# A change to a kernel

A Trainium2 kernel in raw Bass. Each change is traced through the code before it is run; then its result is given, and at the end why.

## The inputs

From the reference program:

~~~python
D_MODEL = 1024
BATCH = 1
SEQ = 512
DEPTH = 2
CHUNK = 64
Q_BLOCK = 128
ROPE_THETA = 10000.0
NORM_EPS = 1e-6
A_HEADS = 4
A_QK_DIM = 64
A_V_DIM = 2 * A_QK_DIM
B_HEADS = 8
B_Q_RANK = 256
B_KV_RANK = 128
B_NOPE_DIM = 64
B_ROPE_DIM = 32
B_V_DIM = 64
C_HEADS = 16
C_HEAD_DIM = 64
C_WIDTH = C_HEADS * C_HEAD_DIM
A_Q_COLS = A_HEADS * 2 * A_QK_DIM
A_V_COLS = A_HEADS * A_V_DIM
AB_IN_SPLITS = (A_Q_COLS, A_Q_COLS, A_V_COLS, B_Q_RANK, B_KV_RANK, B_ROPE_DIM)
AB_IN_DIM = sum(AB_IN_SPLITS)
AB_OUT_DIM = A_HEADS * A_V_DIM + B_HEADS * B_V_DIM
D_FF = ((8 * D_MODEL // 3 + 255) // 256) * 256
N_EVEN = (DEPTH + 1) // 2
N_ODD = DEPTH // 2
kernel_name = "hybrid_diff_mla_stickbreak_trunk"
_drawn_inputs = setup_inputs
def setup_inputs(seed: int = 0) -> dict:
    key = jax.random.key(seed)
    keys = list(jax.random.split(key, 32))
    def dense(shape, fan_in):
        return jax.random.normal(keys.pop(), shape, jnp.float32) * fan_in ** -0.5
    def gain(shape):
        return 1.0 + 0.02 * jax.random.normal(keys.pop(), shape, jnp.float32)
    return {
        "x": jax.random.normal(keys.pop(), (BATCH, SEQ, D_MODEL), jnp.float32),
        "norm_mix": gain((DEPTH, D_MODEL)),
        "norm_ffn": gain((DEPTH, D_MODEL)),
        "ab_w_in": dense((N_EVEN, D_MODEL, AB_IN_DIM), D_MODEL),
        "a_q_norm": gain((N_EVEN, A_QK_DIM)),
        "a_k_norm": gain((N_EVEN, A_QK_DIM)),
        "a_lambda": 0.1 * jax.random.normal(keys.pop(), (N_EVEN, 4, A_QK_DIM), jnp.float32),
        "a_out_norm": gain((N_EVEN, A_V_DIM)),
        "b_q_a_norm": gain((N_EVEN, B_Q_RANK)),
        "b_w_q_b": dense((N_EVEN, B_Q_RANK, B_HEADS * (B_NOPE_DIM + B_ROPE_DIM)), B_Q_RANK),
        "b_kv_a_norm": gain((N_EVEN, B_KV_RANK)),
        "b_w_kv_b": dense((N_EVEN, B_KV_RANK, B_HEADS * (B_NOPE_DIM + B_V_DIM)), B_KV_RANK),
        "b_q_nope_norm": gain((N_EVEN, B_NOPE_DIM)),
        "b_q_rope_norm": gain((N_EVEN, B_ROPE_DIM)),
        "b_k_nope_norm": gain((N_EVEN, B_NOPE_DIM)),
        "b_k_rope_norm": gain((N_EVEN, B_ROPE_DIM)),
        "ab_w_out": dense((N_EVEN, AB_OUT_DIM, D_MODEL), AB_OUT_DIM),
        "c_w_in": dense((N_ODD, D_MODEL, 3 * C_WIDTH), D_MODEL),
        "c_w_out": dense((N_ODD, C_WIDTH, D_MODEL), C_WIDTH),
        "ffn_w_gate": dense((DEPTH, D_MODEL, D_FF), D_MODEL),
        "ffn_w_up": dense((DEPTH, D_MODEL, D_FF), D_MODEL),
        "ffn_w_down": dense((DEPTH, D_FF, D_MODEL), D_FF),
    }
def setup_inputs(seed=0):
    import zlib
    import numpy as np
    out = dict(_drawn_inputs(seed))
    spreads = {}
    factors = {'norm_ffn': 3.15,
     'a_q_norm': 4.466,
     'a_k_norm': 5.018,
     'a_out_norm': 4.832,
     'b_q_a_norm': 8.0,
     'b_kv_a_norm': 8.0,
     'b_q_nope_norm': 8.0,
     'b_q_rope_norm': 8.0,
     'b_k_nope_norm': 8.0,
     'b_k_rope_norm': 8.0}
    for name, (base, spread) in spreads.items():
        noise = np.random.default_rng([zlib.crc32(name.encode()), seed]).standard_normal(out[name].shape)
        drawn = base * np.exp(spread * noise) if base else spread * noise
        out[name] = jnp.asarray(drawn.astype(out[name].dtype))
    for name, factor in factors.items():
        out[name] = (out[name] * factor).astype(out[name].dtype)
    return out
~~~

## The kernel

This version passes the check below. Parts that the changes do not touch are left out, as marked.

~~~python
import math
import numpy as np
import concourse.bass as bass
from concourse import mybir
F32 = mybir.dt.float32
F32R = mybir.dt.float32r
ALU = mybir.AluOpType
ACT = mybir.ActivationFunctionType
AX = mybir.AxisListType.X
P = 128
D = 1024
SEQ = 512
KT = D // P
NB = SEQ // P
CHUNK = 64
EPS = 1e-6
THETA = 10000.0
BIG = -1e30
A_HEADS, A_DIM = 4, 64
B_HEADS, B_NOPE, B_ROPE, B_V = 8, 64, 32, 64
B_QK = B_NOPE + B_ROPE
# ... lines 22 to 27 left out
WSLOTS = 3
W_IN = KT * P
W_DOWN = HALF_F * P
# ... lines 31 to 47 left out
MATS = ["ident", "ones"]
# ... lines 49 to 51 left out
T_M = 0
# ... lines 53 to 59 left out
Z_O = 320
# ... lines 61 to 69 left out
T_L0 = 484
# ... lines 71 to 91 left out
def trunk(nc, xt, w_ab, w_in, w_down, mats, masks_a, masks_c, tabs, rows, vecs, out):
    cursor = [nc.sbuf_base]
    def place(name, shape, dt, at=None):
        size = 4 * int(np.prod(shape[1:]))
        off = cursor[0] if at is None else at
        off = (off + 31) // 32 * 32
        t = nc.alloc_sbuf_tensor_at(name, list(shape), dt, offset=off)
        if at is None:
            cursor[0] = off + size
        return t, off + size
    def pair(name, shape, at=None):
        a, end = place(name + "_hi", shape, F32R, at)
        b, end = place(name + "_lo", shape, F32R, None if at is None else end)
        return (a, b), end
    x, _ = place("x", [P, KT, SEQ], F32)
    wraw, _ = place("wraw", [P, WSLOTS, W_DOWN], F32)
# ... lines 108 to 114 stand in the diff
    r0 = cursor[0]
    rstd, _ = place("rstd", [P, SEQ], F32)
    r0 = (r0 + 31) // 32 * 32
    h0 = cursor[0]
    (hhi, hlo), _ = pair("h", [P, KT, SEQ])
    phase0 = cursor[0]
    (mhi, mlo), _ = pair("mixed", [P, KT, SEQ])
    qb, _ = place("qb", [P, B_HEADS, NB, B_QK], F32)
    kb, _ = place("kb", [P, B_HEADS, NB, B_NOPE], F32)
    vb0 = cursor[0]
    vb, _ = place("vb", [P, NB, B_HEADS, 2 * B_V], F32R)
    pt0 = cursor[0]
# ... lines 127 to 134 stand in the diff
    tbk, _ = place("tbk", [P, NB, 2 * B_ROPE], F32)
    t2, _ = place("t2", [P, 2 * NB * 2 * A_DIM], F32)
    assert cursor[0] <= nc.sbuf_usable_end, cursor[0]
    half = 4 * KT * SEQ
    q0 = phase0 + 2 * half
    assert vb0 == phase0 + 2 * half + 4 * B_HEADS * NB * (B_QK + B_NOPE)
    latn, end = place("latn", [P, NB, LAT], F32, at=phase0 + half // 2)
    assert end <= phase0 + half - 4 * 2 * NB * B_ROPE
    t2b, _ = place("t2b", [P, 2 * NB * B_ROPE], F32, at=phase0 + half - 4 * 2 * NB * B_ROPE)
    lat_sq, end = place("lat_sq", [P, NB, LAT], F32, at=phase0 + half)
    bk_sq, end = place("bk_sq", [P, 2, 4 * B_NOPE], F32, at=phase0 + half + half // 2)
    pj_sq, end = place("pj_sq", [P, 2, SEQ], F32, at=phase0 + 2 * half - 2 * 4 * SEQ)
# ... lines 147 to 153 stand in the diff
    assert end <= bq0
    bo, end = place("bo", [P, SEQ], F32, at=r0)
    krs, end = place("krs", [P, NB, B_ROPE], F32, at=r0)
    krpad, end = place("krpad", [P, NB, B_QK], F32, at=end)
    assert end <= r0 + 4 * SEQ
    qa, _ = place("qa", [P, 2, NB, 4 * A_DIM], F32, at=phase0)
    ka, _ = place("ka", [P, 2, NB, 4 * A_DIM], F32, at=phase0 + half)
    vsize = 4 * NB * 2 * P
    kb0 = q0 + 4 * B_HEADS * NB * B_QK
# ... lines 163 to 171 stand in the diff
    sqn, end = place("sqn", [P, 4, SEQ], F32, at=vb0)
    ssum, _ = place("ssum", [P, SEQ], F32, at=end)
    zeros = ptlo
    f_of = (pair("f0", [P, HALF_F, SEQ], at=phase0)[0], pair("f1", [P, HALF_F, SEQ], at=phase0)[0])
    end = phase0 + 2 * 4 * HALF_F * SEQ
    fy, end = place("fy", [P, SEQ], F32, at=end)
    fs, end = place("fs", [P, SEQ], F32, at=end)
    fu, end = place("fu", [P, SEQ], F32, at=end)
    fa, end = place("fa", [P, SEQ], F32, at=end)
    assert end <= vb0
    c0 = phase0 + 2 * 4 * KT * SEQ
    (cqhi, cqlo), end = pair("cq", [P, 2, SEQ], at=c0)
    ck, end = place("ck", [P, 2, SEQ], F32R, at=end)
    cv, end = place("cv", [P, NB, 2, P], F32R, at=end)
    cyq, end = place("cyq", [P, SEQ], F32, at=end)
    cyk, end = place("cyk", [P, SEQ], F32, at=end)
    cyv, end = place("cyv", [P, SEQ], F32, at=end)
    cmats, end = place("cmats", [P, 2, P], F32R, at=end)
    csmask, end = place("csmask", [P, 2, 256], F32R, at=end)
    (cz0, cz0lo), end = pair("cs0", [P, TWS], at=end)
    (cz1, cz1lo), end = pair("cs1", [P, TWS], at=end)
    cshi, cslo = (cz0, cz1), (cz0lo, cz1lo)
    ca0, end = place("ca0", [P, TWS], F32, at=end)
    ca1, end = place("ca1", [P, TWS], F32, at=end)
    ca = (ca0, ca1)
    cs, end = place("cs", [P, TWS], F32, at=end)
    co, _ = place("co", [P, SEQ], F32, at=end)
    assert end + 4 * SEQ <= nc.sbuf_usable_end, end
    crawm, end = place("crawm", [P, 768], F32, at=end - 4 * TWS)
    bank = [nc.alloc_psum_tensor(f"bank{i}", [P, SEQ], F32) for i in range(8)]
    sems = {}
    def S(name):
        if name not in sems:
            sems[name] = nc.alloc_semaphore(name)
        return sems[name]
    def wait(eng, name, value):
        if not isinstance(value, int) or value > 0:
            eng.wait_ge(S(name), value)
    M = {n: mat[:, i, :] for i, n in enumerate(MATS)}
    def v(col, n=1, rows=P):
# ... lines 212 to 224 left out
    def load_chunk(sp, g, s, src, width, at=0):
        wait(sp, "w_lo", g - (WSLOTS - 1))
        sp.dma_start(wraw[:, s, at:at + width], src).then_inc(S(f"w_in{s}"), 16)
    def split_hi(act, g, s, use, width=W_IN, at=0):
        act.wait_ge(S(f"w_in{s}"), 16 * use)
        wait(act, "chunk_done", g - (WSLOTS - 1))
        nc.scalar.activation(whi[:, s, at:at + width], wraw[:, s, at:at + width], ACT.Copy).then_inc(S("w_hi"), 1)
# ... lines 232 to 236 left out
    def split_lo(pool, g, s, width, at=0):
# ... lines 238 to 280 left out
    def rs_sum_pe(sources, cols, nh, b):
        for i in range(NB):
            for n, (src, rows) in enumerate(sources):
                last = nc.tensor.matmul(bank[b][:, i * nh:(i + 1) * nh], src[0:rows, i * P:(i + 1) * P],
                                        cols[0:rows, :], start=(n == 0), stop=(n == len(sources) - 1))
        last.then_inc(S("rs_sum"), 1)
# ... lines 287 to 290 left out
    def rs_act(act, name, n):
        r = ROOT[name]
        m, y = tiny[:, T_M:T_M + n], tiny[:, T_Y:T_Y + n]
        act.wait_ge(S("rs_mean"), r + 1)
        nc.scalar.activation(y, m, ACT.Ln).then_inc(S("rs_ln"), 1)
        act.wait_ge(S("rs_ln"), r + 1)
        nc.scalar.activation(y, y, ACT.Exp, scale=-0.5).then_inc(S("rs_exp"), 1)
    def rs_newton_dve(dve, name, n, at):
        r = ROOT[name]
        m, y, a = (tiny[:, t:t + n] for t in (T_M, T_Y, T_A))
        n_before = 2 * (r if r < ROOT["b0"] else r - len(POOL_ROOTS))
        dve.wait_ge(S("rs_exp"), r + 1)
        wait(dve, "rs_root", r)
        nc.vector.scalar_tensor_tensor(a, m, -0.5, y, ALU.mult, ALU.mult).then_inc(S("rs_step"), 1)
        dve.wait_ge(S("rs_step"), n_before + 1)
        nc.vector.tensor_tensor(a, a, y, ALU.mult).then_inc(S("rs_step"), 1)
        dve.wait_ge(S("rs_step"), n_before + 2)
        nc.vector.scalar_tensor_tensor(tiny[:, at:at + n], a, 1.5, y, ALU.add, ALU.mult).then_inc(S("rs_root"), 1)
# ... lines 309 to 321 left out
    def rs_spread_pe(pe, name, b):
        pe.wait_ge(S("rs_root"), ROOT[name] + 1)
        for i in range(NB):
            z = tiny[:, Z_O + i:Z_O + i + 1]
            last = nc.tensor.matmul(bank[b][:, i * P:(i + 1) * P], z.broadcast_to([P, P]), M["ident"], start=True,
                                    stop=True)
        last.then_inc(S("rs_spread"), 1)
# ... lines 329 to 522 left out
    OUT, TRQ, TRK = 5, 3, 4
# ... lines 524 to 527 left out
    def col(t, n=1):
        return tiny[:, t:t + n]
# ... lines 530 to 607 left out
    def lat_lo_dve(dve, k):
        dve.wait_ge(S("l_hi"), k + 1)
        hi, lo = lat_parts(k)
        nc.vector.scalar_tensor_tensor(lo, bank[LAT_BANK[k]][:], v(LAT_V[k]), hi, ALU.mult,
                                       ALU.subtract).then_inc(S("l_lo"), 1)
    def rope_kr_dve(dve):
# ... lines 614 to 623 left out
        nc.vector.tensor_tensor(o, krs[:], tbk[:, :, 0:B_ROPE], ALU.mult).then_inc(S("kr_c"), 1)
# ... lines 625 to 632 left out
    def kr_hi_act(act):
        act.wait_ge(S("kr_t"), 1)
        r = slice(B_NOPE, B_QK)
        nc.scalar.activation(bkhi[r, :], bank[LAT_BANK[0]][r, :], ACT.Copy).then_inc(S("kr_hi"), 1)
    def kr_lo_dve(dve):
        dve.wait_ge(S("kr_hi"), 1)
        r = slice(B_NOPE, B_QK)
        nc.vector.tensor_tensor(bklo[r, :], bank[LAT_BANK[0]][r, :], bkhi[r, :], ALU.subtract).then_inc(S("kr_lo"), 1)
# ... lines 641 to 647 left out
    def bq_pe(pe, hf, i):
# ... lines 649 to 660 left out
        last.then_inc(S("bq" if i < NB - 1 else "chunk_done"), 1)
    def bkv_pe(pe, hf, i):
# ... lines 663 to 668 left out
        o, c, w = bank[KV_BANK[n % 3]][:, 0:BKV_N], slice(i * P, (i + 1) * P), slice(token_at(g), token_at(g) + BKV_N)
# ... lines 670 to 672 left out
                         stop=True).then_inc(S("bkv" if i < NB - 1 else "chunk_done"), 1)
    def bq_act(act, hf, i):
        n = NB * hf + i
# ... lines 676 to 682 stand in the diff
            act.wait_ge(S("bq_sum"), n - 1)
        nc.scalar.activation(bq_sq[:, i % 2, :], bank[i % 2][:, 0:BQ_N], ACT.Square).then_inc(S("bq_sq"), 1)
    def bq_dve(dve, hf, i):
# ... lines 686 to 688 left out
        nc.vector.reduce_sum(tiny[:, T_BS + 48 * hf + 32 + i:T_BS + 48 * hf + 48:NB], y[:, :, B_NOPE:B_QK], AX).then_inc(S("bq_sum"), 1)
# ... lines 690 to 697 left out
    def bkv_dve(dve, hf, i):
# ... lines 699 to 704 left out
        nc.vector.tensor_tensor(vb[:, i, heads, B_V:2 * B_V], b[:, 256:512].rearrange("p (h n) -> p h n", h=4),
                                vb[:, i, heads, 0:B_V], ALU.subtract).then_inc(S("bv_lo"), 1)
# ... lines 707 to 716 left out
    def b_pair_pool(pool, pr):
# ... lines 718 to 721 left out
        wait(pool, "b_rope", 4 * pr)
# ... lines 723 to 731 left out
        nc.gpsimd.tensor_tensor(t[:, :, :, 0:s], q[:, :, :, c + s:B_QK], tab(B_ROPE, s), ALU.mult).then_inc(S("b_rope"), 1)
# ... lines 733 to 735 left out
        nc.gpsimd.tensor_tensor(q[:, :, :, c:B_QK], q[:, :, :, c:B_QK], tab(0, B_ROPE), ALU.mult).then_inc(S("b_rope"), 1)
        pool.wait_ge(S("b_rope"), 4 * pr + 3)
        nc.gpsimd.tensor_tensor(q[:, :, :, c:B_QK], q[:, :, :, c:B_QK], t, ALU.add).then_inc(S("b_rope"), 1)
        pool.wait_ge(S("b_rope"), 4 * pr + 4)
        nc.gpsimd.tensor_tensor(flat(qb, c, B_QK), flat(qb, c, B_QK), root(32, B_ROPE), ALU.mult).then_inc(S("b_qk"), 1)
# ... lines 741 to 749 left out
    def pj_pe(pe, p, c, i):
# ... lines 751 to 759 left out
        for k in range(4):
# ... lines 761 to 763 left out
            nc.tensor.matmul(o, tok(hlo, 4 * c + k, i), whi[:, slot(g), w], start=False, stop=False,
                             skip_group_check=True)
# ... lines 766 to 785 left out
    def qk_rope_pool(pool, p):
# ... lines 787 to 793 left out
        wait(pool, "pj_add", p)
        nc.gpsimd.tensor_tensor(u[:, :, :, 0:s], o[:, :, :, s:2 * s], of(A_DIM, s), ALU.mult).then_inc(S("pj_t"), 1)
        nc.gpsimd.tensor_tensor(u[:, :, :, s:2 * s], o[:, :, :, 0:s], of(A_DIM + s, s), ALU.mult).then_inc(S("pj_t"), 1)
        pool.wait_ge(S("pj_t"), 3 * p + 2)
        nc.gpsimd.tensor_tensor(o, o, of(0, A_DIM), ALU.mult).then_inc(S("pj_t"), 1)
        pool.wait_ge(S("pj_t"), 3 * p + 3)
        nc.gpsimd.tensor_tensor(o, o, u, ALU.add).then_inc(S("pj_add"), 1)
    def k_scale_pool(pool, p):
# ... lines 802 to 805 left out
        nc.gpsimd.tensor_tensor(o, o, spread(z, [P, 16, A_DIM]), ALU.mult).then_inc(S("pj_k"), 1)
# ... lines 807 to 819 left out
    def va_dve(dve, p, t):
        dve.wait_ge(S("va_hi"), NB * (p - 4) + 2 * t + 2)
        for i in (2 * t, 2 * t + 1):
            nc.vector.scalar_tensor_tensor(valo[p - 4][:, i, :], pj_of(i), col(Z_LAT + 3 * NB + i),
                                           vahi[p - 4][:, i, :], ALU.mult, ALU.subtract).then_inc(S("va_lo"), 1)
# ... lines 825 to 829 left out
    def pt_trans_pe(pe):
        for c, blocks in enumerate((((0, 0), (1, 0), (2, 0), (3, 0)), ((1, 1), (2, 1), (3, 1)), ((3, 3), (2, 2), (3, 2)))):
            for n, (b, kb) in enumerate(blocks):
                at = (4 - len(blocks) + n) * P
                last = nc.tensor.transpose(bank[c][:, at:at + P], pn[:, PO[b] + kb * P:PO[b] + (kb + 1) * P], M["ident"])
            last.then_inc(S("h_t"), 1)
    def pt_parts(t, c):
        at, lo, hi = PT_AT[c]
# ... lines 838 to 840 left out
    def b_scores_pe(pe, u):
        pe.wait_ge(S("h_qlo"), u + 1)
# ... lines 843 to 849 stand in the diff
            o, w = b_score_of(b), SW[b]
            for n, (a, c) in enumerate(((bqhi, bkhi), (bqhi, bklo), (bqlo, bkhi))):
                last = nc.tensor.matmul(o, a[:, b * P:(b + 1) * P], c[:, 0:w], start=(n == 0), stop=(n == 2),
                                        skip_group_check=True)
# ... lines 854 to 869 left out
    def b_probs_act(act, u, c):
        b, n = B_MAX[c]
        act.wait_ge(S("h_r"), 3 * u + c + 1)
        for j in range(b, b + n):
            nc.scalar.activation(p_of(pn, j), p_of(pn, j), ACT.Copy, scale=col(T_R + j)).then_inc(S("h_p"), 1)
# ... lines 875 to 877 left out
    def b_pt_act(act, u, c):
        act.wait_ge(S("h_t"), 3 * u + c + 1)
        hi, src = pt_parts(pthi, c)
        nc.scalar.activation(hi, src, ACT.Copy).then_inc(S("h_phi"), 1)
    def b_pt_dve(dve, u, c):
        dve.wait_ge(S("h_phi"), 3 * u + c + 1)
        hi, src = pt_parts(pthi, c)
        nc.vector.tensor_tensor(pt_parts(ptlo, c)[0], src, hi, ALU.subtract).then_inc(S("h_plo"), 1)
    def b_values_pe(pe, u, kb):
        pe.wait_ge(S("h_plo"), 3 * u + min(kb + 1, 3))
        if kb == 0:
            wait(pe, "b_add", u)
# ... lines 890 to 897 left out
    def b_lower_act(act, u):
        act.wait_ge(S("h_o"), u + 1)
        if u >= 2:
            act.wait_ge(S("h_mlo"), u - 1)
        nc.scalar.activation(bo[b_rows(u), :], bank[OUT][B_V:P, :], ACT.Copy).then_inc(S("b_lower"), 1)
    def b_add_dve(dve, u):
        dve.wait_ge(S("b_lower"), u + 1)
        r = b_rows(u)
        nc.vector.tensor_tensor(bo[r, :], bank[OUT][0:B_V, :], bo[r, :], ALU.add).then_inc(S("b_add"), 1)
    def b_mhi_act(act, u):
        act.wait_ge(S("b_add"), u + 1)
        r = b_rows(u)
        nc.scalar.activation(mhi[r, A_HEADS + u // 2, :], bo[r, :], ACT.Copy).then_inc(S("h_mhi"), 1)
    def b_mlo_dve(dve, u):
        dve.wait_ge(S("h_mhi"), u + 1)
        r = b_rows(u)
        nc.vector.tensor_tensor(mlo[r, A_HEADS + u // 2, :], bo[r, :], mhi[r, A_HEADS + u // 2, :],
                                ALU.subtract).then_inc(S("h_mlo"), 1)
    def b_qk_pe(pe, u):
        pe.wait_ge(S("b_qk"), u // 2 + 1)
        pe.wait_ge(S("b_nope"), 2 * (u // 2) + 2)
        if u:
            pe.wait_ge(S("h_qlo"), u)
# ... lines 921 to 925 left out
        if u:
            pe.wait_ge(S("h_klo"), u)
# ... lines 928 to 932 left out
    def b_qk_act(act, u):
        act.wait_ge(S("h_qt"), u + 1)
        nc.scalar.activation(bqhi[0:B_QK, :], bank[TRQ][0:B_QK, :], ACT.Copy,
                             scale=tiny[0:B_QK, T_BQ:T_BQ + 1]).then_inc(S("h_qhi"), 1)
        act.wait_ge(S("h_kt"), u + 1)
        nc.scalar.activation(bkhi[0:B_NOPE, :], bank[TRK][0:B_NOPE, :], ACT.Copy,
                             scale=v(V_BK, rows=B_NOPE)).then_inc(S("h_khi"), 1)
    def b_qk_dve(dve, u):
        dve.wait_ge(S("h_qhi"), u + 1)
        nc.vector.scalar_tensor_tensor(bqlo[0:B_QK, :], bank[TRQ][0:B_QK, :], tiny[0:B_QK, T_BQ:T_BQ + 1], bqhi[0:B_QK, :],
                                       ALU.mult, ALU.subtract).then_inc(S("h_qlo"), 1)
        dve.wait_ge(S("h_khi"), u + 1)
        nc.vector.scalar_tensor_tensor(bklo[0:B_NOPE, :], bank[TRK][0:B_NOPE, :], v(V_BK, rows=B_NOPE),
                                       bkhi[0:B_NOPE, :], ALU.mult, ALU.subtract).then_inc(S("h_klo"), 1)
    OF_B = dict(s=3, mx=0, nm=3, e=NB, r=3, p=NB, t=3, phi=3, plo=3)
    def at_a(what, value):
        return S("h_" + what), value + B_HEADS * OF_B.get(what, 1)
# ... lines 950 to 962 stand in the diff
        if b == 2 and u == 0:
# ... lines 964 to 977 stand in the diff
        return col(Z_Q + 16 * (u // 2) + 4 * b + 2 * (u % 2) + j, n)
    def a_max_dve(dve, u, b):
        if b < 2:
            dve.wait_ge(*at_a("s", 5 * u + b + 1))
            nc.vector.reduce_max(col(T_MX + 2 * b, 2), bank[b][:].rearrange("p (j n) -> p j n", j=2),
                                 AX).then_inc(S("h_mx"), 1)
        else:
            for j in range(2):
                dve.wait_ge(*at_a("s", 5 * u + 3 + (j + 1 if b == 3 else 0)))
                last = nc.vector.reduce_max(col(T_MX + 2 * b + j), a_score_of(b, j), AX)
            last.then_inc(S("h_mx"), 1)
        dve.wait_ge(*at_a("mx", NB * u + b + 1))
# ... lines 990 to 993 left out
    def a_exp_act(act, u, b):
        act.wait_ge(*at_a("nm", NB * u + b + 1))
# ... lines 996 to 998 left out
    def a_probs_dve(dve, u, c):
        b, n = B_MAX[c]
        l = col(T_L + 2 * b, 2 * n).rearrange("p (b j) -> p b j", j=2)
        dve.wait_ge(*at_a("e", 8 * u + 2 * (b + n)))
        nc.vector.reciprocal(col(T_R + b, n), l[:, :, 1]).then_inc(S("h_r"), 1)
        dve.wait_ge(*at_a("r", 3 * u + c + 1))
# ... lines 1005 to 1010 left out
    def a_l0_act(act, u):
        act.wait_ge(*at_a("e", 8 * u + 8))
        nc.scalar.activation(col(T_L0, NB), tiny[:, T_L:T_L + 8:2], ACT.Square, scale=EPS ** 0.5).then_inc(S("a_l0"), 1)
    def a_ptrans_pe(pe, u):
        pe.wait_ge(*at_a("p", NB * u + NB))
        pt_trans_pe(pe)
    def a_pt_act(act, u, c):
        act.wait_ge(*at_a("t", 3 * u + c + 1))
        hi, src = pt_parts(pthi, c)
        nc.scalar.activation(hi, src, ACT.Copy).then_inc(S("h_phi"), 1)
    def a_pt_dve(dve, u, c):
        dve.wait_ge(*at_a("phi", 3 * u + c + 1))
        hi, src = pt_parts(pthi, c)
        nc.vector.tensor_tensor(pt_parts(ptlo, c)[0], src, hi, ALU.subtract).then_inc(S("h_plo"), 1)
    def a_values_pe(pe, u, kb):
        pe.wait_ge(*at_a("plo", 3 * u + min(kb + 1, 3)))
        if kb == 0:
# ... lines 1028 to 1034 stand in the diff
            last = nc.tensor.matmul(bank[OUT][:, TQ[kb]:SEQ], a[:, kb, c], t[:, V_AT[kb]:V_AT[kb] + TW[kb]],
                                    start=(kb == 0 and n == 0), stop=(kb == NB - 1 and n == 2))
        if kb == NB - 1:
            last.then_inc(S("h_o"), 1)
    def a_qk_pe(pe, u):
        pe.wait_ge(S("pj_add"), 4)
        if u == 0:
# ... lines 1042 to 1054 stand in the diff
    def a_qk_act(act, u):
# ... lines 1056 to 1080 stand in the diff
        if u:
            act.wait_ge(*at_a("mlo", u))
# ... lines 1083 to 1108 stand in the diff
    def out_step_pe(g, e, b, k, first, start, stop):
        w = slice((4 * e + k) * P, (4 * e + k + 1) * P)
        nc.tensor.matmul(b, whi[:, slot(g), w], mhi[:, first + k, :], start=start, stop=False)
        nc.tensor.matmul(b, whi[:, slot(g), w], mlo[:, first + k, :], start=False, stop=False)
        return nc.tensor.matmul(b, wlo[:, slot(g), w], mhi[:, first + k, :], start=False, stop=stop)
    def ob_pe(pe, u, e, tiles=range(4)):
        g = G_OB + u
        if tiles[0] == 0:
            pe.wait_ge(S("w_lo"), g + 1)
            if u == 0 and e == 0:
                pe.wait_ge(S("h_mlo"), B_HEADS - 2)
                pe.wait_ge(S("va_lo"), 2 * NB)
            else:
                pe.wait_ge(S("ob_x"), 2 * u + e)
        if u == 0 and e == 0 and tiles[-1] == 3:
            pe.wait_ge(S("h_mlo"), B_HEADS)
        for k in tiles:
            last = out_step_pe(g, e, bank[7][:], k, A_HEADS, k == 0, k == 3)
        if tiles[-1] == 3:
            last.then_inc(S("chunk_done" if e else "ob"), 1)
# ... lines 1129 to 1136 left out
    def oa_pe(pe, d, tiles):
        g, e, b = G_OA + d // 2, d % 2, bank[OA_BANK[d % 4]][:]
        if tiles[0] == 0:
# ... lines 1140 to 1142 left out
            elif d == 0:
                pe.wait_ge(*at_a("mlo", A_HEADS - 1))
            elif d == 1:
                pe.wait_ge(S("ob_x"), KT)
            elif d == 3:
                pe.wait_ge(S("a_og"), A_HEADS)
        if tiles[-1] == A_HEADS - 1:
            pe.wait_ge(*at_a("mlo", A_HEADS))
# ... lines 1151 to 1280 left out
    def c_slot_act(act, u, t):
        act.wait_ge(S(f"c_{t}y"), u + 1)
        for j in range(2):
            r = slice(C_DIM * j, C_DIM * (j + 1))
            if t == "k":
                nc.scalar.activation(ck[0:C_DIM, j, :], cyk[r, :], ACT.Copy).then_inc(S("c_khi"), 1)
            else:
                for half in range(2):
                    nc.scalar.activation(cqhi[C_DIM * half:C_DIM * (half + 1), j, :], cyq[r, :],
                                         ACT.Copy).then_inc(S("c_qhi"), 1)
    def c_slot_dve(dve, u, t):
        for j in range(2):
            r = slice(C_DIM * j, C_DIM * (j + 1))
            if t == "k":
                dve.wait_ge(S("c_khi"), u * 2 + (j + 1))
                nc.vector.tensor_tensor(ck[C_DIM:P, j, :], cyk[r, :], ck[0:C_DIM, j, :],
                                        ALU.subtract).then_inc(S("c_klo"), 1)
            else:
                dve.wait_ge(S("c_qhi"), u * 4 + (2 * j + 1))
                nc.vector.tensor_tensor(cqlo[0:C_DIM, j, :], cyq[r, :], cqhi[0:C_DIM, j, :],
                                        ALU.subtract).then_inc(S("c_qlo"), 1)
# ... lines 1302 to 1311 left out
    def c_v_act(act, u):
        act.wait_ge(S("c_vt"), u + 1)
        src, hi, _ = c_v_parts()
        nc.scalar.activation(hi, src, ACT.Copy).then_inc(S("c_vhi"), 1)
    def c_v_dve(dve, u):
        dve.wait_ge(S("c_vhi"), u + 1)
        src, hi, lo = c_v_parts()
        nc.vector.tensor_tensor(lo, src, hi, ALU.subtract).then_inc(S("c_vlo"), 1)
    with nc.Block() as block:
        @block.sync
        def _(sp):
            def load_ab(g):
                load_chunk(sp, g, slot(g), w_ab[g, :, 0:width_of(g)], width_of(g), token_at(g))
            for d in range(KT):
                sp.dma_start(x[:, d, :], xt[d, :, :]).then_inc(S(f"x_in{d}"), 16)
                if d in (0, 2, 4):
                    load_ab(d // 2)
            sp.dma_start(mat[:], mats[:, :, :]).then_inc(S("mat_in"), 16)
# ... lines 1330 to 1337 stand in the diff
                    with sp.Fori(0, loops) as i:
                        for j in range(WSLOTS):
                            load_chunk(sp, i * WSLOTS + (g0 + j), slot(g0 + j),
# ... lines 1341 to 1348 left out
            sp.wait_ge(S("chunk_done"), G_OA + 1)
            sp.dma_start(crawm[:], masks_c[:, :]).then_inc(S("crawm_in"), 16)
# ... lines 1351 to 1365 left out
            for d in range(KT):
                sp.wait_ge(*at_net(1, "x", KT + d + 1))
                sp.dma_start(out[d, :, :], x[:, d, :]).then_inc(S("out"), 16)
            sp.wait_ge(S("out"), 16 * KT)
        @block.gpsimd
        def _(pool):
# ... lines 1372 to 1405 left out
            for u in range(B_HEADS):
                if u % 2 == 0 and u < 6:
                    b_pair_pool(pool, u // 2 + 1)
# ... lines 1409 to 1415 stand in the diff
                elif u in (3, 5):
                    rs_newton_pool(pool, ("k0", "k1")[u // 4], 16, Z_K + 16 * (u // 4))
                elif u == 7:
                    rs_newton_pool(pool, "q1", 16, Z_Q + 16)
# ... lines 1420 to 1425 stand in the diff
                norm_pool(pool, 1, d)
                if d % 2:
# ... lines 1428 to 1446 left out
        def _(act):
# ... lines 1448 to 1489 left out
            for u in range(B_HEADS):
# ... lines 1491 to 1506 left out
                if 0 < u < B_HEADS - 1:
                    b_mhi_act(act, u - 1)
                if u < B_HEADS - 1:
                    hi_static(act, 14 + u)
# ... lines 1511 to 1516 stand in the diff
            b_lower_act(act, B_HEADS - 1)
            b_mhi_act(act, B_HEADS - 2)
            for u in range(A_HEADS):
# ... lines 1520 to 1540 stand in the diff
            rs_act(act, f"o{A_HEADS - 1}", NB)
            a_mhi_act(act, A_HEADS - 1)
            for d in range(KT):
                oa_act(act, d)
            rs_act(act, "n1", NB)
            ffn_act(act, 0, 2)
            act.preload_act_table_set("natural_log_exp_and_others")
            rs_act(act, "n2", NB)
# ... lines 1549 to 1591 left out
            def c_lower_act(u, j):
                act.wait_ge(S("c_o"), u * 2 + (j + 1))
                nc.scalar.activation(co[C_DIM * j:C_DIM * (j + 1), :], bank[CO][C_DIM:P, :],
                                     ACT.Copy).then_inc(S("c_lower"), 1)
            def cout_act(u, j):
                act.wait_ge(S("c_out"), u * 2 + (j + 1))
                r = slice(C_DIM * j, C_DIM * (j + 1))
                nc.scalar.activation(tile_at(mhi, u, r), as3(co[r, :], u), ACT.Copy).then_inc(S("c_mhi"), 1)
# ... lines 1600 to 1608 left out
        def _(dve):
            nc.vector.memset(zeros[:, 0:SEQ].bitcast(F32), 0.0).then_inc(S("zeros"), 1)
            nc.vector.memset(col(T_EPS), EPS)
            nc.vector.memset(bqlo[M0:P, :].bitcast(F32), 0.0).then_inc(S("cmask"), 1)
            nc.vector.memset(bklo[M0:P, :].bitcast(F32), 0.0).then_inc(S("cmask"), 1)
# ... lines 1614 to 1628 left out
            rs_newton_dve(dve, "lat", 16, Z_LAT)
            lat_scale_dve(dve)
            dve.wait_ge(S("lam_exp"), 1)
            nc.vector.tensor_tensor(tiny[:, T_LD:T_LD + 1], tiny[:, T_LE + 1:T_LE + 2], tiny[:, T_LE:T_LE + 1],
                                    ALU.subtract).then_inc(S("lam"), 1)
            dve.wait_ge(S("lam"), 1)
# ... lines 1635 to 1644 stand in the diff
            for t in range(2):
                qk_sum_dve(dve, 0, t)
            for what, i in B_ORDER:
# ... lines 1648 to 1686 left out
            for u in range(A_HEADS):
                a_max_dve(dve, u, 0)
                a_max_dve(dve, u, 1)
# ... lines 1690 to 1715 stand in the diff
            rs_newton_dve(dve, f"o{u}", NB, Z_O)
            a_on_dve(dve, u)
            a_mlo_dve(dve, u)
# ... lines 1719 to 1731 left out
            def c_out_lo(u, j):
                dve.wait_ge(S("c_mhi"), u * 2 + (j + 1))
                r = slice(C_DIM * j, C_DIM * (j + 1))
                nc.vector.tensor_tensor(tile_at(mlo, u, r), as3(co[r, :], u), tile_at(mhi, u, r),
                                        ALU.subtract).then_inc(S("c_mlo"), 1)
# ... lines 1737 to 1785 left out
        def _(pe):
# ... lines 1787 to 1789 left out
            pe.wait_ge(S("zeros"), 1)
# ... lines 1791 to 1794 left out
            nc.tensor.matmul(bank[5][:, 0:2], M["ones"], tiny[:, T_LP:T_LP + 2], start=True,
                             stop=True).then_inc(S("lam_sum"), 1)
# ... lines 1797 to 1817 left out
            for u in range(B_HEADS):
# ... lines 1819 to 1826 left out
                pj_pe(pe, p, c, 2)
                b_ptrans_pe(pe, u)
                pj_pe(pe, p, c, 3)
# ... lines 1830 to 1846 stand in the diff
                ob_pe(pe, u, 1)
                for kb in range(NB):
                    a_values_pe(pe, u, kb)
            u = A_HEADS - 1
# ... lines 1851 to 1903 left out
            ffn_pe(pe, 1, 3)
def constants():
# ... lines 1906 to 1918 stand in the diff
    masks_c[:, P:2 * P] = -1.0
    masks_c[:, 256:384] = later
    masks_c[:, 512:640] = BIG
    masks_c[:, 640:768] = later
    def table(half):
        freq = np.power(f(THETA), -np.arange(half, dtype=f) / f(half)).astype(f)
        ang = (np.arange(SEQ, dtype=f)[:, None] * freq[None, :]).astype(f)
        c, s = np.cos(ang), np.sin(ang)
# ... lines 1927 to 1961 left out
        rows.append(np.stack([gate, up], axis=1).reshape(-1, P, W_IN))
# ... lines 1963 to 2000 left out
~~~

## The check

Each version is built for the chip and then run in the instruction-level simulator with its race detector on. The run must end, and the outputs must be finite and agree with the reference within bounds. A version can fail by a data race, a semaphore race, a deadlock, NaN or inf, wrong values, a read of memory that it has not written, or a refusal by the build. The simulator fills memory that was never written with NaN and refuses most reads of bytes that still belong to an earlier tile.

## Change 1, to the kernel above

~~~diff
--- before.py
+++ after.py
@@ -108,7 +108,7 @@
     (whi, wlo), _ = pair("w", [P, WSLOTS, W_DOWN])
     mat, _ = place("mat", [P, len(MATS), P], F32)
     ident_r, _ = place("ident_r", [P, P], F32R)
-    cmask, _ = place("cmask", [P, 2, 256], F32R)
+    cursor[0] += 4 * 2 * 256
     vec, _ = place("vec", [P, V_N], F32)
     tiny, _ = place("tiny", [P, T_N], F32)
     cursor[0] += 128
@@ -127,8 +127,9 @@
     (pthi, ptlo), _ = pair("pt", [P, TWS])
     pn, _ = place("pn", [P, TWS], F32)
     bq0 = cursor[0]
-    (bqhi, bqlo), _ = pair("bq", [P, SEQ])
-    (bkhi, bklo), _ = pair("bk", [P, SEQ])
+    aq2, _ = place("aq2", [P, 2, SEQ], F32R)
+    ak2, _ = place("ak2", [P, 2, SEQ], F32R)
+    bqhi, bqlo, bkhi, bklo = aq2[:, 0, :], aq2[:, 1, :], ak2[:, 0, :], ak2[:, 1, :]
     tq, _ = place("tq", [P, NB, 2 * A_DIM], F32)
     tk, _ = place("tk", [P, NB, 2 * A_DIM], F32)
     tbq, _ = place("tbq", [P, NB, 2 * B_ROPE], F32)
@@ -147,7 +148,7 @@
     bq_sq, end = place("bq_sq", [P, 2, 4 * B_QK], F32, at=phase0 + half // 2)
     rawt, end = place("rawt", [P, NB * 2 * (A_DIM + B_ROPE)], F32, at=q0)
     rawg, end = place("rawg", [P, 4 * (A_DIM + B_ROPE)], F32, at=end)
-    rawm, end = place("rawm", [P, 2, 256 + SEQ], F32, at=end)
+    rawm, end = place("rawm", [P, 2, SEQ], F32, at=end)
     assert end <= q0 + 4 * B_HEADS * NB * B_QK
     (qlhi, qllo), end = pair("ql", [P, 2, SEQ], at=pt0)
     (kvhi, kvlo), end = pair("kvl", [P, SEQ], at=end)
@@ -163,9 +164,9 @@
     vahi = [place(f"va{n}_hi", [P, NB, 2 * P], F32R, at=at)[0] for n, at in enumerate((q0, q0 + vsize))]
     valo = [place(f"va{n}_lo", [P, NB, 2 * P], F32R, at=at)[0] for n, at in enumerate((kb0, q0 + 2 * vsize))]
     M0 = B_QK
-    (akhi, aklo), end = pair("ak", [P, SEQ], at=bq0)
-    (aqhi, aqlo), end = pair("aq", [P, 2, SEQ], at=end)
-    assert end <= bq0 + 4 * (4 * SEQ + 4 * NB * A_DIM + 4 * NB * B_ROPE)
+    aq1, end = place("aq1", [P, 2, SEQ], F32R, at=bq0 + 4 * 4 * SEQ)
+    ak1, end = place("ak1", [P, 2, SEQ], F32R, at=end)
+    assert end <= cursor[0]
     e1, end = place("e1", [P, TWS], F32, at=h0)
     on, end = place("on", [P, SEQ], F32, at=end)
     osq, end = place("osq", [P, SEQ], F32, at=end)
@@ -676,7 +677,7 @@
         act.wait_ge(*at_bq(hf, i))
         if n == 0:
             act.wait_ge(S("tabs"), 4)
-            act.wait_ge(S("cmask"), 5)
+            act.wait_ge(S("cmask"), 4)
         y = bank[i % 2][:, 0:BQ_N].rearrange("p (h n) -> p h n", h=4)
         nc.scalar.activation(qb[:, 4 * hf:4 * hf + 4, i, :], y, ACT.Copy).then_inc(S("bq_ev"), 1)
         if n >= 2:
@@ -843,7 +844,7 @@
         pe.wait_ge(S("h_klo"), u + 1)
         if u == 0:
             pe.wait_ge(S("kr_lo"), 1)
-            pe.wait_ge(S("cmask"), 5)
+            pe.wait_ge(S("cmask"), 4)
         else:
             pe.wait_ge(S("h_plo"), 3 * u)
         for b in range(NB):
@@ -950,13 +951,14 @@
     def a_score_of(b, j):
         if b < 2:
             return bank[b][:, 256 * j:256 * j + 256]
-        return bank[(2, 6)[j]][:, 0:384] if b == 2 else bank[j][:]
+        return bank[(2, 6)[j]][:, 0:384] if b == 2 else bank[(TRQ, TRK)[j]][:]
     def a_scores_pe(pe, u, b):
         if b == 0:
             pe.wait_ge(*at_a("qlo", 2 * u + 2))
-            pe.wait_ge(*at_a("klo", u + 1))
+            pe.wait_ge(*at_a("klo", 2 * u + 2))
+            pe.wait_ge(S("a_dup"), 2 * u + 2)
             if u == 0:
-                pe.wait_ge(S("a_zero"), 4)
+                pe.wait_ge(S("a_rows"), 4)
                 pe.wait_ge(S("h_plo"), 3 * B_HEADS)
             else:
                 pe.wait_ge(*at_a("plo", 3 * u))
@@ -964,14 +966,10 @@
             pe.wait_ge(S("va_lo"), NB + 2)
         w = SW[b]
         for j in range(2):
-            if b == 3:
-                pe.wait_ge(*at_a("e", 8 * u + 2 * j + 2))
             o = a_score_of(b, j)
-            for n, (a, c) in enumerate(((aqhi, akhi), (aqhi, aklo), (aqlo, akhi))):
-                nc.tensor.matmul(o, a[:, j, b * P:(b + 1) * P], c[:, 0:w], start=(n == 0), stop=False,
-                                 skip_group_check=True)
-            last = nc.tensor.matmul(o[:, w - 256:w], ident_r[:], cmask[:, 0 if b == 0 else 1, :], start=False,
-                                    stop=True, skip_group_check=True)
+            for n, (a, c) in enumerate(((aq1, ak1), (aq2, ak2))):
+                last = nc.tensor.matmul(o, a[:, j, b * P:(b + 1) * P], c[:, j, 0:w], start=(n == 0), stop=(n == 1),
+                                        skip_group_check=True)
             if j or b == 3:
                 last.then_inc(S("h_s"), 1)
     def zq(u, b, j=0, n=1):
@@ -1028,7 +1026,7 @@
             if u == 0:
                 pe.wait_ge(S("b_add"), B_HEADS)
             else:
-                pe.wait_ge(S("a_og"), u)
+                pe.wait_ge(S("a_on"), u)
         hi, lo = vahi[u // 2], valo[u // 2]
         c = slice(P * (u % 2), P * (u % 2) + P)
         for n, (a, t) in enumerate(((hi, pthi), (hi, ptlo), (lo, pthi))):
@@ -1042,13 +1040,13 @@
             pe.wait_ge(S("h_qlo"), B_HEADS)
             pe.wait_ge(S("h_klo"), B_HEADS)
         else:
-            pe.wait_ge(*at_a("qlo", 2 * u))
-            pe.wait_ge(*at_a("klo", u))
-            wait(pe, "a_on", u - 1)
+            pe.wait_ge(*at_a("e", 8 * u - 1))
         for i in range(NB):
             last = nc.tensor.transpose(bank[TRQ][:, i * P:(i + 1) * P], qa[:, u // 2, i, P * (u % 2):P * (u % 2) + P], M["ident"])
         last.then_inc(S("h_qt"), 1)
         pe.wait_ge(S("pj_k"), u // 2 + 1)
+        if u:
+            pe.wait_ge(*at_a("e", 8 * u))
         for i in range(NB):
             last = nc.tensor.transpose(bank[TRK][:, i * P:(i + 1) * P], ka[:, u // 2, i, P * (u % 2):P * (u % 2) + P], M["ident"])
         last.then_inc(S("h_kt"), 1)
@@ -1056,25 +1054,36 @@
         act.wait_ge(*at_a("qt", u + 1))
         for j in range(2):
             r = slice(64 * j, 64 * j + 64)
-            nc.scalar.activation(aqhi[r, j, :], bank[TRQ][r, :], ACT.Copy).then_inc(S("h_qhi"), 1)
+            nc.scalar.activation(aq1[0:A_DIM, j, :], bank[TRQ][r, :], ACT.Copy).then_inc(S("h_qhi"), 1)
         act.wait_ge(*at_a("kt", u + 1))
-        nc.scalar.activation(akhi[:], bank[TRK][:], ACT.Copy).then_inc(S("h_khi"), 1)
+        for j in range(2):
+            r = slice(64 * j, 64 * j + 64)
+            nc.scalar.activation(ak1[0:A_DIM, j, :], bank[TRK][r, :], ACT.Copy).then_inc(S("h_khi"), 1)
+    def a_dup_act(act, u):
+        act.wait_ge(*at_a("qhi", 2 * u + 2))
+        nc.scalar.activation(aq2[0:A_DIM, :, :], aq1[0:A_DIM, :, :], ACT.Copy).then_inc(S("a_dup"), 1)
+        act.wait_ge(*at_a("khi", 2 * u + 2))
+        nc.scalar.activation(ak1[A_DIM:P, :, :], ak1[0:A_DIM, :, :], ACT.Copy).then_inc(S("a_dup"), 1)
     def a_qk_dve(dve, u):
         for j in range(2):
             dve.wait_ge(*at_a("qhi", 2 * u + j + 1))
             r = slice(64 * j, 64 * j + 64)
-            nc.vector.tensor_tensor(aqlo[r, j, :], bank[TRQ][r, :], aqhi[r, j, :], ALU.subtract).then_inc(S("h_qlo"), 1)
-        dve.wait_ge(*at_a("khi", u + 1))
-        nc.vector.tensor_tensor(aklo[:], bank[TRK][:], akhi[:], ALU.subtract).then_inc(S("h_klo"), 1)
-    def a_zero_pool(pool):
+            nc.vector.tensor_tensor(aq1[A_DIM:P, j, :], bank[TRQ][r, :], aq1[0:A_DIM, j, :],
+                                    ALU.subtract).then_inc(S("h_qlo"), 1)
+        for j in range(2):
+            dve.wait_ge(*at_a("khi", 2 * u + j + 1))
+            r = slice(64 * j, 64 * j + 64)
+            nc.vector.tensor_tensor(ak2[0:A_DIM, j, :], bank[TRK][r, :], ak1[0:A_DIM, j, :],
+                                    ALU.subtract).then_inc(S("h_klo"), 1)
+    def a_rows_pool(pool):
         pool.wait_ge(S("h_s"), 3 * B_HEADS)
         pool.wait_ge(S("pj_add"), 4)
         pool.wait_ge(S("w_lo"), 14 + B_HEADS - 1)
-        for n, t in enumerate((aqhi, aqlo)):
-            nc.gpsimd.memset(t[64:128, 0, :].bitcast(F32), 0.0).then_inc(S("a_zero"), 1)
-            pool.wait_ge(S("a_zero"), 2 * n + 1)
-            nc.gpsimd.memset(t[0:64, 1, :].bitcast(F32), 0.0).then_inc(S("a_zero"), 1)
-            pool.wait_ge(S("a_zero"), 2 * n + 2)
+        for n, t in enumerate((aq2, ak2)):
+            nc.gpsimd.memset(t[A_DIM:M0, :, :].bitcast(F32), 0.0).then_inc(S("a_rows"), 1)
+            pool.wait_ge(S("a_rows"), 2 * n + 1)
+            nc.gpsimd.tensor_copy(t[M0:P, 1, :], t[M0:P, 0, :]).then_inc(S("a_rows"), 1)
+            pool.wait_ge(S("a_rows"), 2 * n + 2)
     def a_osq_act(act, u):
         act.wait_ge(*at_a("o", u + 1))
         nc.scalar.activation(osq[:], bank[OUT][:], ACT.Square).then_inc(S("a_osq"), 1)
@@ -1083,26 +1092,26 @@
         nc.scalar.activation(on[:], bank[OUT][:], ACT.Copy, scale=col(T_OG)).then_inc(S("a_og"), 1)
     def a_osum_pe(pe, u):
         pe.wait_ge(S("a_osq"), u + 1)
-        if u < A_HEADS - 1:
-            pe.wait_ge(*at_a("klo", u + 2))
-        rs_sum_pe([(osq, P)], M["ones"][:, 0:1], 1, TRK)
+        pe.wait_ge(S("a_og"), u + 1)
+        rs_sum_pe([(osq, P)], M["ones"][:, 0:1], 1, OUT)
     def a_omean_dve(dve, u):
         dve.wait_ge(S("rs_sum"), SUM[f"o{u}"] + 1)
         dve.wait_ge(S("a_l0"), u + 1)
         dve.wait_ge(S("rs_root"), ROOT[f"o{u}"])
-        nc.vector.scalar_tensor_tensor(col(T_M, NB), bank[TRK][:, 0:NB], 1.0 / (2 * A_DIM), col(T_L0, NB), ALU.mult,
+        nc.vector.scalar_tensor_tensor(col(T_M, NB), bank[OUT][:, 0:NB], 1.0 / (2 * A_DIM), col(T_L0, NB), ALU.mult,
                                        ALU.add).then_inc(S("rs_mean"), 1)
     def a_ospread_pe(pe, u):
-        if u < A_HEADS - 1:
-            pe.wait_ge(*at_a("qlo", 2 * u + 4))
-        rs_spread_pe(pe, f"o{u}", TRQ)
+        rs_spread_pe(pe, f"o{u}", OUT)
     def a_on_dve(dve, u):
         dve.wait_ge(S("rs_spread"), SPREAD[f"o{u}"] + 1)
         dve.wait_ge(S("a_og"), u + 1)
-        nc.vector.tensor_tensor(on[:], on[:], bank[TRQ][:], ALU.mult).then_inc(S("a_on"), 1)
+        nc.vector.tensor_tensor(on[:], on[:], bank[OUT][:], ALU.mult).then_inc(S("a_on"), 1)
     def a_mhi_act(act, u):
         act.wait_ge(S("a_on"), u + 1)
         nc.scalar.activation(mhi[:, u, :], on[:], ACT.Copy).then_inc(S("h_mhi"), 1)
+    def a_mlo_pool(pool, u):
+        pool.wait_ge(*at_a("mhi", u + 1))
+        nc.gpsimd.tensor_tensor(mlo[:, u, :], on[:], mhi[:, u, :], ALU.subtract).then_inc(S("h_mlo"), 1)
     def a_mlo_dve(dve, u):
         dve.wait_ge(*at_a("mhi", u + 1))
         nc.vector.tensor_tensor(mlo[:, u, :], on[:], mhi[:, u, :], ALU.subtract).then_inc(S("h_mlo"), 1)
@@ -1330,8 +1339,7 @@
             load_ab(3)
             sp.dma_start(rawt[:], tabs[:, :]).then_inc(S("tabs_in"), 16)
             sp.dma_start(rawg[:], rows[:, :]).then_inc(S("rows_in"), 16)
-            sp.dma_start(rawm[:, :, 0:256], masks_a[:, :, 0:256]).then_inc(S("masks_in"), 16)
-            sp.dma_start(rawm[B_QK:P, :, 256:], masks_a[B_QK:P, :, 256:]).then_inc(S("masks_in"), 16)
+            sp.dma_start(rawm[B_QK:P, :, :], masks_a[:, :, :]).then_inc(S("masks_in"), 16)
             def run(g0, n, src, first, width):
                 loops = n // WSLOTS
                 if loops > 1:
@@ -1409,7 +1417,7 @@
                 if u in ROPE_AT:
                     qk_rope_pool(pool, ROPE_AT.index(u))
                 if u == B_HEADS - 1:
-                    a_zero_pool(pool)
+                    a_rows_pool(pool)
                 lo(14 + u)
                 if u == 1:
                     rs_newton_pool(pool, "q0", 16, Z_Q)
@@ -1420,6 +1428,8 @@
                 if u in (5, 7):
                     k_scale_pool(pool, u // 2)
             for u in range(A_HEADS):
+                if u:
+                    a_mlo_pool(pool, u - 1)
                 lo(22 + u)
             lo(26)
             for d in range(KT):
@@ -1511,6 +1521,8 @@
                 if u in (1, 3):
                     qk_act(act, 2 + u // 2, 0)
                     qk_act(act, 2 + u // 2, 1)
+                if u == B_HEADS - 1:
+                    a_dup_act(act, 0)
                 if u in (5, 7):
                     va_act(act, 2 + u // 2, 0)
                     va_act(act, 2 + u // 2, 1)
@@ -1520,21 +1532,22 @@
                 if u:
                     a_osq_act(act, u - 1)
                 a_exp_act(act, u, 0)
-                if u:
-                    rs_act(act, f"o{u - 1}", NB)
                 a_exp_act(act, u, 1)
                 if u == 0:
                     b_mhi_act(act, B_HEADS - 1)
                     hi_static(act, 14 + B_HEADS - 1)
                 a_exp_act(act, u, 2)
+                if u:
+                    rs_act(act, f"o{u - 1}", NB)
                 a_exp_act(act, u, 3)
                 if u:
                     a_mhi_act(act, u - 1)
                 a_l0_act(act, u)
+                for c in range(3):
+                    a_pt_act(act, u, c)
                 if u < A_HEADS - 1:
                     a_qk_act(act, u + 1)
-                for c in range(3):
-                    a_pt_act(act, u, c)
+                    a_dup_act(act, u + 1)
                 hi_static(act, 22 + u)
             hi_static(act, 26)
             a_osq_act(act, A_HEADS - 1)
@@ -1635,10 +1648,9 @@
             nc.vector.tensor_scalar(tiny[:, T_NLAM:T_NLAM + 1], tiny[:, T_LD:T_LD + 1], -LAM0, None,
                                     ALU.add).then_inc(S("lam"), 1)
             dve.wait_ge(S("lam"), 2)
-            dve.wait_ge(S("masks_in"), 32)
-            nc.vector.tensor_copy(cmask[:], rawm[:, :, 0:256]).then_inc(S("cmask"), 1)
-            nc.vector.tensor_copy(bqhi[M0:P, :], rawm[M0:P, 0, 256:]).then_inc(S("cmask"), 1)
-            nc.vector.tensor_copy(bkhi[M0:P, :], rawm[M0:P, 1, 256:]).then_inc(S("cmask"), 1)
+            dve.wait_ge(S("masks_in"), 16)
+            nc.vector.tensor_copy(bqhi[M0:P, :], rawm[M0:P, 0, :]).then_inc(S("cmask"), 1)
+            nc.vector.tensor_copy(bkhi[M0:P, :], rawm[M0:P, 1, :]).then_inc(S("cmask"), 1)
             lat_lo_dve(dve, 0)
             lat_lo_dve(dve, 1)
             lat_lo_dve(dve, 2)
@@ -1690,26 +1702,24 @@
                 if u == 0:
                     b_add_dve(dve, B_HEADS - 1)
                     b_mlo_dve(dve, B_HEADS - 2)
-                if u:
-                    a_omean_dve(dve, u - 1)
                 a_max_dve(dve, u, 2)
-                if u:
-                    rs_newton_dve(dve, f"o{u - 1}", NB, Z_O)
                 if u == 0:
                     b_mlo_dve(dve, B_HEADS - 1)
                 a_max_dve(dve, u, 3)
+                if u:
+                    a_omean_dve(dve, u - 1)
                 a_probs_dve(dve, u, 0)
+                if u:
+                    rs_newton_dve(dve, f"o{u - 1}", NB, Z_O)
                 a_probs_dve(dve, u, 1)
                 if u:
                     a_on_dve(dve, u - 1)
                 a_probs_dve(dve, u, 2)
-                if u:
-                    a_mlo_dve(dve, u - 1)
                 ob_dve(dve, u, 0)
+                for c in range(3):
+                    a_pt_dve(dve, u, c)
                 if u < A_HEADS - 1:
                     a_qk_dve(dve, u + 1)
-                for c in range(3):
-                    a_pt_dve(dve, u, c)
                 ob_dve(dve, u, 1)
             u = A_HEADS - 1
             a_omean_dve(dve, u)
@@ -1830,17 +1840,13 @@
                 for kb in range(NB):
                     b_values_pe(pe, u, kb)
             for u in range(A_HEADS):
-                a_scores_pe(pe, u, 0)
-                a_scores_pe(pe, u, 1)
+                for b in range(NB):
+                    a_scores_pe(pe, u, b)
                 if u:
                     a_osum_pe(pe, u - 1)
-                a_scores_pe(pe, u, 2)
-                if u == 0:
-                    ob_pe(pe, u, 0, range(3))
-                a_scores_pe(pe, u, 3)
+                ob_pe(pe, u, 0)
                 if u:
                     a_ospread_pe(pe, u - 1)
-                ob_pe(pe, u, 0, range(3, 4) if u == 0 else range(4))
                 if u < A_HEADS - 1:
                     a_qk_pe(pe, u + 1)
                 a_ptrans_pe(pe, u)
@@ -1906,13 +1912,11 @@
     f = np.float32
     i = np.arange(P)
     mats = np.stack([np.eye(P, dtype=f), np.ones((P, P), f)], axis=1)
-    hidden = np.where(i[:, None] // CHUNK < i[None, :] // CHUNK, f(BIG), f(0))
-    masks_a = np.zeros((P, 2, 256 + SEQ), f)
-    masks_a[:, 0, :P], masks_a[:, 0, P:256], masks_a[:, 1, P:256] = hidden, BIG, hidden
+    masks_a = np.zeros((P - B_QK, 2, SEQ), f)
     chunk = np.arange(SEQ) // CHUNK
     for c in range(SEQ // CHUNK):
-        masks_a[B_QK + c, 0, 256:] = chunk == c
-        masks_a[B_QK + c, 1, 256:] = np.where(chunk > c, f(BIG), f(0))
+        masks_a[c, 0] = chunk == c
+        masks_a[c, 1] = np.where(chunk > c, f(BIG), f(0))
     later = np.where(i[None, :] <= i[:, None], f(BIG), f(0))
     masks_c = np.zeros((P, 768), f)
     masks_c[:, 0:P] = -(i[:, None] >= i[None, :]).astype(f)
~~~

### Trace

1. Hunks in order.
- `cmask` (2048 bytes) becomes a bare cursor gap.
- `bq`/`bk` pairs become `aq2`, `ak2` with four views.
- `rawm` shrinks.
- `aq1`, `ak1` are placed at `bq0 + 8192`.
- Two `cmask` waits drop from 5 to 4.
- A scores become two stacked matmuls; block 3 moves to banks 3 and 4.
- `a_values_pe` waits `a_on`.
- `a_qk_pe` waits on `e`.
- `a_qk_act`/`a_qk_dve` write stacked halves; `a_dup_act` and `a_rows_pool` are new.
- `a_osum`, `a_omean`, `a_ospread`, `a_on` move from banks 4 and 3 to `OUT` (5).
- `a_mlo_pool` is new.
- The mask DMA, the ACT, DVE, Pool and PE orders, and `constants` follow.

2. Space. `aq2` and `ak2` take 4096 bytes each, as the old pairs did. `tq`, `tk`, `tbq`, `tbk`, `t2` take 2048+2048+1024+1024+4096 = 10240. `aq1`+`ak1` take 8192, inside that. `ak1` now covers `tbq`, `tbk` and half of `t2`, unlike the old layout. Are these dead? `a_qk_pe(0)` waits `pj_add` 4 (last rope) and `h_qlo` 8. The latter descends from `b_qk` 4, the last pair rope, whose table reads are behind `b_rope` 4*pr+4. Closed.

3. Arithmetic of the stacked score. `aq1·ak1` is [qhi; qlo]·[khi; khi]. `aq2·ak2` is [qhi; 0; indicator]·[klo; 0; mask]. The sum is the former three products plus BIG where key chunk exceeds query chunk. Mask rows start at `M0 = 96`. Half 0 holds `bqhi`/`bkhi` rows, and `a_rows_pool` copies them to half 1. Rows 64-95 of both halves are zeroed by `memset`. All 128 rows have a writer, with `a_rows` reaching 2+2 = 4.

4. Engine legality. `a_qk_dve` reads PSUM at 0 or 64 and SBUF at 0, so only one SBUF input exists; the cross-quadrant rule needs two. Pool touches SBUF only. The `cmask` count is two memsets plus two copies = 4, and `masks_in` is one DMA = 16. Both agree.

5. Could the new writes hit `aq2`/`ak2` while B unit 7 reads? Pool waits `h_s` 24. ACT waits `qt`/`kt` of A unit 0, and DVE waits the `qhi`/`khi` that ACT raises behind them. The exact position of `a_qk_pe(0)` is left out, but the old `akhi` at `bq0` lay over `bqhi` behind those same waits. The Trainium skill's TensorE page states that MATMULs complete in program order, so a transpose issued after the scores carries their completion. For u=1 and u=3, `a_qk_pe(u)` is printed after the four scores of u-1. Closed for those.

6. Counts. `qlo`, `klo`, `khi` rise by two per unit and the waits are 2u+2. `a_dup` rises by two: u=0 gives 2, u=3 gives 8. `h_s` gets 1+1+1+2 = 5, as `a_max_dve` expects. Block 3 overwrites banks 3 and 4 after `qlo`/`klo`, the last readers. `a_qk_pe(u)` waits e 8u-1, then 8u: for u=1, 7 frees bank 3 and 8 frees bank 4. Max reads precede exp through `h_nm`. Closed.

7. `h_mlo` now has two incrementers. Is DVE's eighth increment ordered before Pool's ninth? `ob_pe(0,0)` has tiles 0..3, so it waits `h_mlo` 8. `a_ospread_pe(0)` follows on PE, then `a_on` 1, `mhi`, Pool. Units 1 and 2 wait `mlo` u before refilling `on`. DVE's twelfth follows `mlo` 3 the same way. No semaphore race.

8. Deadlock. In trip u=1 ACT does osq/og, exp 0-2, then `rs_act`, which waits for `a_omean_dve` after `a_max` 3. PE issues all four scores and `a_osum_pe(0)` first, without needing those exps. DVE newton follows `rs_act`. `a_on` needs the spread, which follows `ob_pe(1,0)`, whose `ob_x` 2 comes from trip 0. ACT's `a_pt_act` precedes `a_qk_act(2)`, and PE's transposes into banks 3/4 precede `a_ptrans`. No cycle in the printed lines.

9. Bank `OUT` inside the loop. `a_osum_pe` waits `a_osq` and `a_og`, ending the reads of the values. `a_omean_dve` reads columns 0..3, and `a_ospread_pe` waits `rs_root`, a descendant of that read. `a_on_dve` reads the bank, and `a_values_pe(u)` waits `a_on` u. For u=1..3 this closes.

10. Bank `OUT` after the loop, for unit 3. Who else writes bank 5 there? `oa_pe` writes `bank[OA_BANK[d % 4]]`, and the table is in left-out, unchanged lines. Its guards tell the banks: `d == 1` waits `ob_x` KT, the last reader of bank 7. `d == 3` waits `pe.wait_ge(S("a_og"), A_HEADS)`, which marks ACT's last read of the unit-3 values in `OUT`. So `d == 3` evidently takes bank 5, which was free after `a_og` when the norm used banks 3 and 4.

11. Does a later wait protect it? Only the last tile waits `at_a("mlo", A_HEADS)`. If `d == 3` were issued only with all four tiles, that wait would come before its first matmul and would cover `a_on` 4. But then the `a_og` wait would be redundant. That wait and the `tiles` split show tiles 0..2 meant to run while unit 3 is still being normalised.

12. Consequence. After `a_og` 4, bank 5 now also holds the sums read by `a_omean_dve(3)` and the spread read by `a_on_dve(3)`. The `d == 3` matmuls, which start a group in the whole bank, have no wait on `rs_mean` or on `a_on` 4.
   - Issued between osum and spread, they overwrite what DVE's `bank[OUT][:, 0:NB]` read wants, and the spread then destroys their partial sums.
   - Issued after the spread with tiles 0..2, they meet DVE's read in `a_on_dve`.

   Either way a PE write and a VectorE read of one bank are unordered. The PSUM page says such a pair in one bank and quadrant collides. The exact PE order is in left-out lines.

13. Remaining places. `a_mlo_pool` reads `on` and `mhi` after `mhi`, and the next `on` write waits `mlo`. `a_l0` overwrites `T_L0` only after `rs_act` saw `rs_mean`. Both close.

14. Weighing. The stacked layout and the loop's semaphores hold. The fault found is the tail: norm 3 moved into `OUT`, while the output projection's `d == 3` is released by `a_og` alone. The overwritten sums would also give wrong values, and reopening the bank inside an open group might be refused, but the unordered PE write against the DVE read is met first. The forecast is a data race on bank 5; the remaining doubt is the left-out `OA_BANK` and PE tail.

Verdict before the run: it fails with a data race (chance of passing: 22 in 100).

### Result

The version failed with a data race.

~~~text
PsumBankConflict: PSUM bank conflict (core 0): DVE READ(bank5) and the earlier PE WRITE(bank5) both use PSUM bank 5, partitions 0-31, and nothing orders them: the earlier instruction is PE instruction #1427 and engine DVE is only synchronized with PE instructions through #1409.
Prior Instruction I-6151 :  PE Matmult out=[dt.float32@bank5_set:[[512, 128], [1, 512]]] in=[dt.float32r@mixed_hi_60_set+1024:[[4096, 128], [1, 512]], dt.float32r@w_lo_52_set+2176:[[4224, 128], [1, 128]]] start_tensor_calc=False stop_tensor_calc=False tile_size=(128, 128) tile_position=(0, 0) 
Current Instruction I-3505 : DVE TensorTensor wait:S[a_og]>=4 out=[dt.float32@on_100_set:[[512, 128], [1, 512]]] in=[dt.float32@on_100_set:[[512, 128], [1, 512]], dt.float32@bank5_set:[[512, 128], [1, 512]]] op=AluOpType.mult  update:S[a_on]++1
~~~

## Trying a fix

Step 12 found it, in its second ordering: PE #1427, a `wlo` product into bank 5 at `mhi` tile 2, likely `d == 3`, needs only `a_og` 4; DVE's `a_on_dve(3)` is synchronized with PE through #1409. Bank 5's release must be `a_on` 4.

~~~diff
--- before.py
+++ after.py
@@ -1155,5 +1155,5 @@
                 pe.wait_ge(S("ob_x"), KT)
             elif d == 3:
-                pe.wait_ge(S("a_og"), A_HEADS)
+                pe.wait_ge(S("a_on"), A_HEADS)
         if tiles[-1] == A_HEADS - 1:
             pe.wait_ge(*at_a("mlo", A_HEADS))
~~~

The fourth `a_on` increment follows DVE's read of the spread, and descends from the mean's read and both PE groups, so `d == 3` opens the bank after its last reader. The risk is a deadlock if `a_ospread_pe(3)` stood behind `d == 3` on PE. The message argues against it: DVE has waited for the spread, yet is synchronized only through #1409, before #1427. Faults hidden in the left-out tail remain possible. Chance of passing: 84 in 100.

The patched version passed the check.

The run confirms that `a_on` 4 closes the conflict and that no deadlock follows; the patched version was not run on a chip. The patch cures the fault. It gives up the overlap of `d == 3`'s first tiles with the multiply in `a_on_dve(3)`, and keeps the change whole. "needs only `a_og` 4" holds for printed waits; lines 1140 to 1142 are left out. That `d == 3` takes bank 5 was a guess at `OA_BANK`, and the pass bears it out.

## Why change 1 failed

Two engines on one PSUM bank and quadrant must be ordered; the rule stands in the message and in the Trainium skill's PSUM page. Before the change unit 3's sums and spread lay in banks 4 and 3, so ACT's copy into `on` was the last read of bank 5 and `a_og` was a true release. Results on a chip could be wrong: where the two accesses overlap the page measures wrong data, and the spread could be overwritten.

The trace in hindsight. The trace's forecast was right. Steps 10 to 12 decided it. Step 12's "have no wait on `rs_mean` or on `a_on` 4" is false for the last tile: `at_a("mlo", A_HEADS)` follows `a_on` 4, as step 11 had implied; as to `a_on` 4 it holds for tiles 0..2.

Of step 12's two arms, the message fits the one "issued after the spread with tiles 0..2". Step 14's possible refusal did not occur; the kernel built and ran to the conflict.

Steps 10 and 11 inferred `OA_BANK` and the PE tail from guards, since both are left out; the message confirms bank 5 and an early tile. Step 14's "overwritten sums" belong to the other arm and did not occur: DVE had read the sums and waited for the spread, and was synchronized with PE only through #1409, so the spread was issued before #1427. The message shows the conflict only, not values.

To carry over. When a change adds a later use of a PSUM bank, look for every access by another engine to the same bank and quadrant, outside the loop too, and check that the waits still order each of them against the new use.
